# A change to a kernel

A Trainium2 kernel in raw Bass. Each change is traced through the code before it is run; then its result is given, and at the end why.

## The inputs

From the reference program:

~~~python
D_MODEL = 1024
BATCH = 1
SEQ = 256
DEPTH = 2
CHUNK = 64
N_META = 16
Q_BLOCK = 128
PAD = Q_BLOCK - N_META
N_A_LAYERS = DEPTH // 2
N_B_LAYERS = DEPTH - N_A_LAYERS
RMS_EPS = 1e-6
GN_EPS = 1e-5
ROPE_THETA = 10000.0
MASK_VALUE = -1e30
RET_HEADS = 4
RET_QK_DIM = D_MODEL // RET_HEADS
RET_V_DIM = 2 * D_MODEL // RET_HEADS
RET_IN = 2 * RET_HEADS * RET_QK_DIM + 2 * RET_HEADS * RET_V_DIM
MLA_HEADS = 8
MLA_NOPE = 128
MLA_ROPE = 64
MLA_V = 128
MLA_Q_RANK = 768
MLA_KV_RANK = 512
FFN_HIDDEN = ((8 * D_MODEL + 3 * 256 - 1) // (3 * 256)) * 256
DEPTH_2 = 1
H_A = 8
HD_A = 64
W_A = H_A * HD_A
MOBA_BLOCK = 256
MOBA_TOPK = 3
Q_CHUNK = 64
NUM_BUCKETS = 32
MAX_EXACT = NUM_BUCKETS // 2
MAX_DISTANCE = 128
H_B = 4
HD_B = 128
W_B = H_B * HD_B
CONV_K = 4
DN_CHUNK = 64
N_GROUPS = 4
EXPERTS_PER_GROUP = 8
TOPK_IN_GROUP = 2
D_FF_EXPERT = 256
D_IN = 3 * W_A + 4 * W_B + 2 * H_B + 2 * D_MODEL
N_MOD = 6
EPS = 1e-6
NEG = -1e30
_drawn_inputs = setup_inputs
def setup_inputs(seed=0):
    out = dict(first_inputs(seed))
    for name, value in second_inputs(seed + 1).items():
        if name != "x":
            out[name + "_2"] = value
    return out
def setup_inputs(seed=0):
    import zlib
    import numpy as np
    out = dict(_drawn_inputs(seed))
    spreads = {}
    factors = {'norm_mix_g': 3.749,
     'norm_ffn_g': 4.391,
     'ret_gn_g': 8.0,
     'mla_norm_kv_g': 8.0,
     'mla_kv_a_norm_g': 8.0,
     'mla_q_a_norm_g': 8.0,
     'rel_bias_2': 3.152,
     'final_norm_w_2': 7.78,
     'norm1_w_2': 8.0,
     'norm2_w_2': 4.781,
     'b_mod_2': 3.458,
     'onorm_w_2': 8.0,
     'b_rg_2': 8.0,
     'b_re_2': 23.304}
    for name, (base, spread) in spreads.items():
        noise = np.random.default_rng([zlib.crc32(name.encode()), seed]).standard_normal(out[name].shape)
        drawn = base * np.exp(spread * noise) if base else spread * noise
        out[name] = jnp.asarray(drawn.astype(out[name].dtype))
    for name, factor in factors.items():
        out[name] = (out[name] * factor).astype(out[name].dtype)
    return out
~~~

## The kernel

This version passes the check below. Parts that the changes do not touch are left out, as marked.

~~~python
import numpy as np
import concourse.bass as bass
from concourse import mybir
from concourse.alu_op_type import AluOpType as ALU
from contextlib import ExitStack
F32 = mybir.dt.float32
F32R = mybir.dt.float32r
I32 = mybir.dt.int32
ACT = mybir.ActivationFunctionType
AX = mybir.AxisListType
D = 1024
KD = 8
NMETA = 16
NX = 256
# ... lines 15 to 19 left out
CW = CH * 128
# ... lines 21 to 24 left out
def dense_plan():
# ... lines 26 to 64 left out
    first = {"z": 24, "g": 28, "q": 0, "k": 4}
# ... lines 66 to 81 left out
    at, out = 0, {}
# ... lines 83 to 106 left out
class Queue:
# ... lines 108 to 110 left out
        for tok in after:
# ... lines 112 to 117 left out
    def wait_one(self, sem, n):
        self.clock = max(self.clock, WHEN.get((sem.name, n), 0.0) + 0.08)
        if self.seen.get(sem.name, 0) < n:
# ... lines 121 to 151 left out
    def load(self, slot, out, in_, *after):
        self.n[slot] += 16
        sem, n = self.sems[slot], self.n[slot]
        self.queue.silent(lambda e: e.dma_start(out, in_).then_inc(sem, 16), *after)
        self.busy[0] = max(self.busy[0], self.queue.clock + 1.0) + width(out) * out.shape[0] * 4 / 360e3
        WHEN[sem.name, n] = self.busy[0] + 1.5
        return sem, n
# ... lines 159 to 162 left out
class Program:
# ... lines 164 to 168 left out
        self.bank = [ctx.enter_context(nc.psum_tensor(f"bank{i}", [128, 512], F32)) for i in range(8)]
# ... lines 170 to 175 left out
    def place(self, name, free, at, dtype=F32):
        size = 4
        for n in free:
            size *= n
        assert at % 32 == 0 and at >= SB0 and at + size <= SB1, (name, at, size)
        t = self.nc.alloc_sbuf_tensor_at(name, [128] + list(free), dtype, offset=at)
        return t, (at + size + 31) // 32 * 32
# ... lines 183 to 187 left out
    def now(self):
        return [(q.sem, q.count) for q in (self.pe, self.act, self.dve, self.pool)]
    def mm(self, out, lhsT, rhs, start, stop, *after, last=False):
        f = lambda e: e.matmul(out, lhsT, rhs, start=start, stop=stop)
        n, rows = width(out), out.shape[0]
        if rhs.dtype == F32R:
            cost = max(0.107, n * 0.000425)
        else:
            cost = max(0.213, n * 0.0017) * (1.0 if rows > 64 or n < 256 else 0.52 if rows > 32 else 0.27)
        return self.pe.do(f, *after, cost=cost) if last else self.pe.silent(f, *after, cost=cost)
# ... lines 198 to 200 left out
    def a(self, out, in_, func, *after, scale=1.0, bias=None, accum=None):
        kw = {"scale": scale}
        if bias is not None:
            kw["bias"] = bias
        if accum is not None:
            kw["accum_out"] = accum
        self.table(func)
        return self.act.do(lambda e: e.activation(out, in_, func, **kw), *after,
                           cost=0.1 + width(out) * 0.00083 + 0.09 * (bias is not None) + 0.09 * (not isinstance(scale, float)))
# ... lines 210 to 214 left out
    def tt(self, q, out, x, y, op, *after):
        cost = 0.15 + width(out) * 0.0021 if q is self.pool else 0.065 + width(out) * 0.00104
        return q.do(lambda e: e.tensor_tensor(out, x, y, op), *after, cost=cost)
    def stt(self, q, out, x, s, y, op0, op1, *after):
        return q.do(lambda e: e.scalar_tensor_tensor(out=out, in0=x, scalar=s, in1=y, op0=op0, op1=op1), *after,
                    cost=0.065 + min(width(out), 64) * 0.001 + width(out) * 0.00104)
# ... lines 221 to 259 left out
        for _ in range(STEPS[self.phase]):
# ... lines 261 to 270 left out
        while any(v for k, v in self.lanes.items() if k not in but):
# ... lines 272 to 302 left out
    def first(self):
# ... lines 304 to 325 left out
        hi = self.whi[c % NHI][:, 128 * t:128 * t + 128]
        lo = self.wlo[c % NLO][:, 128 * t:128 * t + 128]
        out = self.bank[bank][:, 0:n]
        ready = self.lo_done[(c, t // 8) if self.tile_at > 3 else "first"]
# ... lines 330 to 332 left out
        last = last or t == CH - 1
        tok = self.mm(out, lo, xhi, False, stop, last=last)
# ... lines 335 to 378 left out
    def groups(self, banks, n, x, done, at=None):
# ... lines 380 to 394 left out
    def split(self, hi, lo, x, *after, q=None, g=None):
# ... lines 396 to 401 left out
    def cut(self, parts, k, hi, lo, x, *after, g=None, then=None):
        t = self.a(hi, x, ACT.Copy, *after, scale=1.0 if g is None else g)
        def rest():
            yield t
            if g is None:
                u = self.tt(self.dve, lo, x, hi.bitcast(F32), ALU.subtract, t)
            else:
                u = self.stt(self.dve, lo, x, g, hi.bitcast(F32), ALU.mult, ALU.subtract, t)
            parts[k] = (hi, lo, u)
            if then:
                then(u)
# ... lines 413 to 415 left out
        self.p, self.acc, self.sq, self.n, self.count, self.eps = p, acc, sq, n, count, eps
        self.k, self.last = 0, None
    def add(self, x, *after):
        p, n = self.p, self.n
        if self.k == 0:
            self.last = self.read = p.tt(p.pool, self.acc[:, 0:n], x, x, ALU.mult, *after)
        else:
            s = self.read = p.tt(p.pool, self.sq[:, 0:n], x, x, ALU.mult, *after, self.last)
            self.last = p.tt(p.pool, self.acc[:, 0:n], self.acc[:, 0:n], self.sq[:, 0:n], ALU.add, s)
        self.k += 1
# ... lines 426 to 471 left out
def layer0(p):
    io, dve, pool, bank, free = p.io, p.dve, p.pool, p.bank, p.bank_free
    at = p.scratch
    both = []
# ... lines 476 to 481 left out
    vraw, at = p.place("vraw", [4, NT], at)
    vh, at = p.place("vtokh", [3, 512], at, F32R)
    vl, at = p.place("vtokl", [3, 512], at, F32R)
    Ph, at = p.place("PTh", [NDEC], at, F32R)
    Pl, at = p.place("PTl", [NDEC], at, F32R)
    sg, at = p.place("sg", [4, NT], at)
    on, at = p.place("on", [3, 512], at)
    zt, at = p.place("zt0", [NT], at)
# ... lines 490 to 494 left out
    sq, _ = p.place("sq0", [NT], at)
    zh, at = p.place("zh", [16, NT], at, F32R)
    zl, at = p.place("zl", [16, NT], at, F32R)
# ... lines 498 to 518 left out
    x, R, acc = p.xa, p.R, p.acc
# ... lines 520 to 522 left out
    norm = Norm(p, p.acc, p.sq, NT, D, 1e-6)
    xs = []
# ... lines 525 to 539 left out
        p.acc_free = done
# ... lines 541 to 561 left out
        free[banks[0]], free[banks[1]] = [c], [d]
# ... lines 563 to 566 left out
    def attention(hd, box):
# ... lines 568 to 590 left out
        free[4], free[5] = [pt[0]], [pt[1], pt[2]]
# ... lines 592 to 637 left out
        for i, (a, b) in enumerate(TILES):
            u = p.a(on[0:b - a, i, :], bank[ob[i]][0:b - a, :], ACT.Identity, t, z_done,
                    scale=rs[0:b - a, 1, i:i + 1], bias=rs[0:b - a, 3, i:i + 1])
# ... lines 641 to 659 left out
        box = {"v": [None] * 4, "g": [None] * 4}
# ... lines 661 to 695 left out
    xs, norm = residual(p, zs, NT, 0, [(p.xa, "norm_ffn0", 0)])
    p.drain("lo")
    return xs[0], norm
def residual(p, x, n, c0, nexts):
    norm = Norm(p, p.acc, p.sq, n, D, 1e-6)
    xs = [Parts(KD, "lo") for _ in nexts]
    def evac(m, b, tok):
        hm = p.h[:, m, c0:c0 + n]
# ... lines 704 to 706 left out
        for i, ((hi, lo), g, skip) in enumerate(nexts):
# ... lines 708 to 714 left out
def ffn(p, xs, norm, n, c0, nexts, at):
    dve, pool, bank, free = p.dve, p.pool, p.bank, p.bank_free
    layer = p.layer
    th, at = p.place(f"th{layer}", [KH, n], at, F32R)
    tl, at = p.place(f"tl{layer}", [KH, n], at, F32R)
    m1, at = p.place(f"m1_{layer}", [2, n], at)
    m3, at = p.place(f"m3_{layer}", [2, n], at)
    s1, at = p.place(f"s1_{layer}", [2, n], at)
    tp, at = p.place(f"tp{layer}", [2, n], at)
    R = p.R[:, 0:n]
    ts = [None] * KH
    box = {}
# ... lines 727 to 751 left out
    if nexts is None:
# ... lines 753 to 755 left out
        p.acc_free = [p.acc_free]
        sh = p.shift()
        xs, xd, na, nb = final_residual(p, ts)
        p.need(lambda: xs[0], "lo")
        xs[0] = (xs[0][0], xs[0][1], [xs[0][2], sh])
# ... lines 761 to 766 left out
def layer1(p, xq, xkv, norm):
    io, dve, pool, bank, free = p.io, p.dve, p.pool, p.bank, p.bank_free
    at = p.scratch
    ckvh, at = p.place("ckvh", [4, NT], at, F32R)
    ckvl, at = p.place("ckvl", [4, NT], at, F32R)
    cqh, at = p.place("cqh", [6, NX], at, F32R)
    cql, at = p.place("cql", [6, NX], at, F32R)
    ct, at = p.place("ct", [2, NT], at)
    kn, at = p.place("kn", [8, NT], at)
    kr, at = p.place("kr", [NT], at)
    xr, at = p.place("xr", [NT], at)
    yr, at = p.place("yr", [2, NT], at)
    vr = ct
    vt, at = p.place("vt", [3, 1024], at)
    qn, at = p.place("qn", [8, NX], at)
    qr, at = p.place("qr", [4, NX], at)
    R2, at = p.place("R2", [NT], at)
    sm, at = p.place("sm", [2, 416], at)
    ex, at = p.place("ex", [2, 416], at)
    mx, at = p.place("mx", [2, 8], at)
    pt1, at = p.place("pt1", [2, 384], at)
    pt0, _ = p.place("pt0", [2, NX], p.acc2_at)
# ... lines 789 to 792 left out
    tab, at = p.place("tab", [NTAB], at)
# ... lines 794 to 798 left out
    R = p.R
    box = {}
# ... lines 801 to 814 left out
        free[b] = [t]
# ... lines 816 to 823 left out
        free[b] = [t]
# ... lines 825 to 848 left out
        free[b] = [t]
# ... lines 850 to 859 left out
    def values():
        for half in range(2):
            for hh in range(4):
# ... lines 863 to 871 left out
                if hh == 3:
                    p.need(lambda: ("R2", "col") in box, "norm")
                    for i, (a, b) in enumerate(TILES):
                        u = p.a(vt[0:b - a, i, 512 * half:512 * half + 512], bank[4 + i][0:b - a, :], ACT.Copy,
                                box[f"vt{i}"], box["R2", "col"][1],
                                scale=box["R2", "col"][0][0:b - a, i:i + 1])
# ... lines 878 to 886 left out
        free[b] = [vin[h]]
# ... lines 888 to 910 left out
        free[b] = [tm[1]]
# ... lines 912 to 932 left out
        free[6], free[7] = [a1], [a0]
# ... lines 934 to 942 left out
        free[b] = [w]
# ... lines 944 to 967 left out
    xs, norm = residual(p, os_, NX, NMETA, [(p.xa, "norm_ffn1", 0)])
# ... lines 969 to 977 left out
        self.out, at = p.place("msb", [512], at)
        self.ring = Ring(p.sp, [p.sem(f"s_wm{i}") for i in range(4)])
        self.inn, self.free, self.summed = {}, {}, None
        self.turned, self.hurry = 0, False
    def load(self, i):
        if i < self.limit and i not in self.inn:
            r, k = divmod(i, 8)
            c = r % 2 * (CW // 2)
            self.inn[i] = self.ring.load(i % 4, self.bufs[i % 4][:, :], self.p.io["wm"][r // 2 * 8 + k][:, c:c + CW // 2],
                                         self.free.get(i - 4), self.p.scratch_free)
# ... lines 988 to 995 left out
        bank = p.bank[7]
# ... lines 997 to 1039 left out
    rb, at = p.place("rb", [8 + 768], at)
    row, at = p.place("brow", [384], at)
# ... lines 1042 to 1052 left out
def final_residual(p, ts):
    n = NX
    na, nb = Norm(p, p.acc, p.sq, n, D, 1e-6), Norm(p, p.acc2, p.sq2, n, D, 1e-6)
    xs, xd = Parts(KD, "lo"), [None] * KD
    hi, lo = p.xd
    def evac(m, b, tok):
        hm = p.h[:, m, NMETA:NT]
# ... lines 1060 to 1075 left out
    hi, lo = p.xd
# ... lines 1077 to 1088 left out
def block2(p, xs, xd, na, nb, ex):
    io, dve, pool, bank, free = p.io, p.dve, p.pool, p.bank, p.bank_free
# ... lines 1091 to 1095 left out
    kq, at = p.place("kq", [8, NX], at)
    vf_at = at
    vf, at = p.place("vf", [4, NX], at)
    c0 = at
    pad, at = p.place("pad", [8, 260], at)
    rr, at = p.place("rr", [2 * NX], at)
    sd, at = p.place("convt", [4, NX], at)
# ... lines 1103 to 1108 left out
    eg, at = p.place("eg", [2, 512], at)
    qa, at = p.place("qa", [4, NX], at)
    ka, at = p.place("ka", [4, NX], at)
    zs, at = p.place("zs", [4, NX], at)
    tk, at = p.place("tk", [24, 8], at)
    mx, at = p.place("mxa", [2, 8], at)
    end_at = at
    cst, at = p.place("cst3", [256], at)
    ss, at = p.place("ss", [2, NX], at)
    vat, _ = p.place("vat", [2, 512], p.acc2_at)
# ... lines 1119 to 1126 left out
    yah, _ = p.place("yah", [4, NX], eg_at, F32R)
    yal, _ = p.place("yal", [4, NX], end_at, F32R)
    oT, _ = p.place("oT", [4, NX], s0)
    oss, _ = p.place("oss", [2, 2, NX], s0 + 4096)
    ybh, _ = p.place("ybh", [4, NX], s0 + 12288, F32R)
    ybl, _ = p.place("ybl", [4, NX], s0 + 8192, F32R)
    bas, _ = p.place("bas", [NX], p.xa_at + 16 * NX * 4)
    gates, _ = p.place("gates", [16, NX], p.xa_at)
# ... lines 1135 to 1145 left out
    box = {}
    R, Rp = rr[:, 0:NX], rr[:, NX:2 * NX]
    def factors():
        yield lambda: [na.last, nb.last] if nb.k == KD else None
        o = bank[7]
        for i, acc in enumerate((p.acc2, p.acc2, p.acc, p.acc)):
            d = p.mm(o[:, i:i + 1], acc[:, 128 * (i % 2):128 * (i % 2) + 128], p.ones[:, 0:1], True, True, na.last,
                     nb.last, free[7] if i == 0 else None, last=i == 3)
        p.acc_free = d
# ... lines 1155 to 1158 left out
        free[7] = [b]
        a = p.stt(dve, v[:, 0:2], v[:, 2:4], 1e-6, v[:, 0:2], ALU.mult, ALU.add, a, b)
# ... lines 1161 to 1165 left out
        box["RR"] = p.cp(dve, Rp, o[:, 0:NX], d, start)
        box["R"] = p.cp(dve, R, o[:, NX:2 * NX])
        free[7] = [box["R"]]
    p.spawn("norm", factors())
# ... lines 1170 to 1173 left out
    zero = p.fill(pool, pad[:, :, 0:3], 0.0, start)
    done = [0]
    def convolve(kind, i, e, x, c):
# ... lines 1177 to 1179 left out
        u = pad[:, e, :]
        out = vf[:, i, :] if kind == 2 else kq[:, 4 * kind + i, :]
        yield [x, t.get(("sd", s))]
        if c is not None:
            x = p.a(u[:, 3:3 + NX], u[:, 3:3 + NX], ACT.Identity, x, bias=c)
        y = p.a(out, u[:, 0:NX], ACT.Copy, x, start, scale=w(0))
        z = p.tt(pool, sd[:, s, :], u[:, 1:1 + NX], w(1).to_broadcast([128, NX]), ALU.mult, x, t.get(("sd", s)), start)
        z = p.tt(pool, out, out, sd[:, s, :], ALU.add, y, z)
        yield z
        z = p.stt(dve, out, u[:, 2:2 + NX], w(2), out, ALU.mult, ALU.add, z)
        z = t["pad", e] = p.stt(dve, out, u[:, 3:3 + NX], w(3), out, ALU.mult, ALU.add, z)
        y = p.a(sd[:, s, :], out, ACT.Tanh, z, scale=0.5)
        yield y
        z = p.stt(dve, out, sd[:, s, :], 1.0, out, ALU.add, ALU.mult, y, start)
# ... lines 1194 to 1196 left out
    def evac_conv(kind, i, b, tok, first=False):
        e, n = turn[0] % 8, turn[0]
        turn[0] += 1
        if first:
            p.need(lambda: "RR" in box, "norm")
        p.need(lambda: done[0] >= n - 7, "conv0", "conv1", "conv2", "conv3")
        out = pad[:, e, 3:3 + NX]
        if first:
            c = tk[:, 20, n:n + 1]
            x = p.cp(dve, c, bank[b][:, NX:NX + 1], tok, start)
            y = p.tt(dve, out, bank[b][:, 0:NX], Rp, ALU.mult, tok, box["RR"], zero, t.get(("pad", e)))
            free[b] = [y]
            x = [x, y]
        else:
            x = p.a(out, bank[b][:, 0:NX], ACT.Copy, tok, zero, t.get(("pad", e)))
            free[b] = [x]
            c = None
        p.spawn("conv%d" % (e % 4), convolve(kind, i, e, x, c))
# ... lines 1215 to 1219 left out
    p.groups([0, 1, 2, 3], NX + 2, xs, [lambda b, tok, i=i: evac_conv(0, i, b, tok, True) for i in range(4)])
    h1 = Parts(KD, "h10", "h11", "h12", "h13")
    tmp, _ = p.place("h1tmp", [4, NX], s0)
    def materialise(k):
        i = k % 4
        yield lambda: [box["RR"], xd[k]] if "RR" in box and xd[k] else None
        after = [xd[k], box.get(("sf", i)), start, box["RR"]]
        if i % 2:
            x = p.stt(dve, tmp[:, i, :], p.h[:, k, NMETA:NT], p.a1[:, k:k + 1], Rp, ALU.mult, ALU.mult, *after)
# ... lines 1229 to 1231 left out
            y = p.stt(dve, h1l[:, k, :], tmp[:, i, :], p.modc[:, k:k + 1], h1h[:, k, :].bitcast(F32), ALU.add,
                      ALU.subtract, y)
        else:
            x = p.tt(pool, tmp[:, i, :], p.h[:, k, NMETA:NT], Rp, ALU.mult, *after)
            yield x
            y = p.ts(dve, tmp[:, i, :], tmp[:, i, :], p.a1[:, k:k + 1], p.modc[:, k:k + 1], ALU.mult, ALU.add, x)
            y = p.a(h1h[:, k, :], tmp[:, i, :], ACT.Copy, y)
            yield y
            y = p.tt(dve, h1l[:, k, :], tmp[:, i, :], h1h[:, k, :].bitcast(F32), ALU.subtract, y)
        box["x", k], box["sf", i] = x, y
        h1[k] = (h1h[:, k, :], h1l[:, k, :], y)
    for k in range(KD):
        p.spawn("h1%d" % (k % 4), materialise(k))
    p.later = {"conv%d" % i: LATE for i in range(4)}
    for i in range(4):
        p.group((4, 5, 0, 1)[i], NX + 2, xs, lambda b, tok: evac_conv(2, i, b, tok, True))
    p.phase, p.later = 5, {}
    x = p.a(wbah[:, :], wba[:, :], ACT.Copy, win)
    tw = p.tt(dve, wbal[:, :], wba[:, :], wbah[:, :].bitcast(F32), ALU.subtract, x)
    p.group(2, NX, h1, lambda b, tok: evac_conv(1, 0, b, tok))
    p.group(3, NX, h1, lambda b, tok: evac_conv(1, 1, b, tok))
    out = bank[0][0:8, 0:NX]
    for k in range(KD):
        hi, lo, tok = p.wanted(h1, k)
# ... lines 1256 to 1258 left out
    x = p.a(bas[0:8, :], out, ACT.Copy, x)
    free[0] = [x]
    box["ba"] = x
    p.group(1, NX, h1, lambda b, tok: evac_conv(1, 2, b, tok))
    p.group(2, NX, h1, lambda b, tok: evac_conv(1, 3, b, tok))
# ... lines 1264 to 1270 left out
    def evac_z(i, b, tok):
        z = p.a(zs[:, i, :], bank[b][:, 0:NX], ACT.Tanh, tok, start, scale=0.5)
        t["z", i] = p.stt(dve, zs[:, i, :], zs[:, i, :], 1.0, bank[b][:, 0:NX], ALU.add, ALU.mult, z)
        free[b] = [t["z", i]]
    gt, dn = {}, {}
    def evac_gate(i, b, tok):
        gt[i] = p.a(gates[:, i, :], bank[b][:, 0:NX], ACT.Tanh, tok, scale=0.5)
        free[b] = [gt[i]]
# ... lines 1279 to 1284 left out
    def evac_qk(key, dst, b, tok):
        dn[key] = free[b] = p.a(dst, bank[b][:, 0:NX], ACT.Copy, tok, start)
        free[b] = [dn[key]]
    def evac_va(i, b, tok):
        dn["v", i] = p.a(vat[:, i, :], bank[b][:, :], ACT.Copy, tok, p.acc_free, box["R"], start)
        free[b] = [dn["v", i]]
    evacs = {"z": evac_z, "g": evac_gate, "q": lambda i, b, tok: evac_qk(("q", i), qa[:, i, :], b, tok),
             "k": lambda i, b, tok: evac_qk(("k", i), ka[:, i, :], b, tok)}
    for j, c in enumerate(ORDER):
        if c == "v":
            p.wide([n[0] % 4, (n[0] + 1) % 4], h1, evac_va)
            n[0] += 2
        else:
            i = ORDER[:j].count(c)
            tile(h1, lambda b, tok: evacs[c](i, b, tok))
    mh, bt = p.place("mh", [8, NX], p.xb_at, F32R)
    ml, bt = p.place("ml", [8, NX], bt, F32R)
    half, ms = {}, Parts(8, "ms")
    def evac_b(i, b, tok):
        if all(ya):
            gone = p.now()
            while ex.load(("moba",), *gone):
                pass
        g = gates[:, 8 + i, :]
        half[i] = p.stt(dve, g, g, 1.0, bank[b][:, 0:NX], ALU.add, ALU.mult, tok, gt[8 + i])
        free[b] = [half[i]]
# ... lines 1311 to 1313 left out
        free[b] = [x]
# ... lines 1315 to 1325 left out
        ms[i] = (mh[:, i, :], ml[:, i, :], x)
# ... lines 1327 to 1330 left out
    p.drain("ms")
    p.acc_free = p.now()
    return ms
def moba(p, e, d, qa, ka, vat, bias, biases, sm, mx, pt, yah, yal, ya, dn):
    dve, bank, free = p.dve, p.bank, p.bank_free
# ... lines 1336 to 1341 left out
    def load(hp, *after):
        if hp < 4:
            i = 2 * (hp % 2) + e
            src = bass.AP(tensor=p.io["skew"].tensor, offset=127 + (2 * hp + e) * 128 * 385, ap=[[384, 128], [1, 256]])
            got[hp] = biases.load(i, bias[i][:, :], src, p.skewed, *after)
# ... lines 1347 to 1359 left out
        free[b] = [tm[1]]
# ... lines 1361 to 1377 left out
        free[b] = [ev]
# ... lines 1379 to 1384 left out
        free[b] = [w]
# ... lines 1386 to 1394 left out
class Delta:
# ... lines 1396 to 1400 left out
    def scalars(self):
        p, m, t = self.p, self.m, self.t
        dve, pool, bank, free, tk = p.dve, p.pool, p.bank, p.bank_free, m["tk"]
# ... lines 1404 to 1413 left out
        free[7] = [a2]
# ... lines 1415 to 1439 left out
        x0 = p.cp(dve, tk[:, 12:15, :].rearrange("p a c -> p (a c)"), bank[7][:, 0:24], x)
        x1 = p.cp(dve, tk[:, 15, :], bank[6][:, 0:8])
        free[7], free[6] = [x0], [x1]
# ... lines 1443 to 1452 left out
        dve, pool, bank, free = p.dve, p.pool, p.bank, p.bank_free
# ... lines 1454 to 1500 left out
        dve, bank, free = p.dve, p.bank, p.bank_free
# ... lines 1502 to 1512 left out
        free[b] = [t["kd", i]]
# ... lines 1514 to 1519 left out
        free[b] = [t["vb", i]]
    def matrices(self, i):
        p, m, t = self.p, self.m, self.t
        dve, pool, bank, free = p.dve, p.pool, p.bank, p.bank_free
# ... lines 1524 to 1548 left out
        free[b4] = [b_]
        b_ = p.a(PT[:, i, :, :], PT[:, i, :, :], ACT.Exp, b_)
        a = p.tt(dve, m["N"][:, i, :, :], four(bank[b6][:, :]), DD, ALU.mult, a, y, p.scratch_free)
        free[b6] = [a]
# ... lines 1553 to 1560 left out
        free[b6] = [t["PT", i]]
# ... lines 1562 to 1565 left out
        free[b4] = [z]
# ... lines 1567 to 1569 left out
        dve, pool, bank, free = p.dve, p.pool, p.bank, p.bank_free
        N, T, Tt, Y, Bm = (m[n][:, i, :, :] for n in ("N", "T", "Tt", "Y", "Bm"))
        b4, b6 = 4 + i, 6 + i
        at = lambda b, h: bank[b][:, 128 * h:128 * h + 128]
# ... lines 1574 to 1580 left out
        free[b4] = [b]
# ... lines 1582 to 1608 left out
        free[b4] = [t["U", i]]
        t["w", i] = p.cp(dve, Bm, four(bank[b6][:, :]), y)
        free[b6] = [t["w", i]]
    def scan(self):
        p, m, t = self.p, self.m, self.t
        dve, pool, bank, free = p.dve, p.pool, p.bank, p.bank_free
# ... lines 1615 to 1656 left out
    def output(self, pr):
        p, m, t = self.p, self.m, self.t
        dve, pool, bank, free = p.dve, p.pool, p.bank, p.bank_free
# ... lines 1660 to 1663 left out
        s = p.a(s2, bank[b][:, :].rearrange("p (h n) -> p h n", h=2), ACT.Square, self.scanned)
# ... lines 1665 to 1668 left out
        y = p.a(oq[:, 4 + 2 * pr:6 + 2 * pr, :], bank[b4][:, :].rearrange("p (h n) -> p h n", h=2), ACT.Copy, x)
        free[b4] = [y]
        yield y
        dd = []
        for e in range(2):
            h = 2 * pr + e
            d = p.stt(dve, oT[:, h, :], bank[b][:, 256 * e:256 * e + 256], p.g("onorm"), oq[:, 4 + h, :], ALU.mult,
# ... lines 1676 to 1678 left out
        for e in range(2):
            h, hi, lo = 2 * pr + e, m["ybh"][:, 2 * pr + e, :], m["ybl"][:, 2 * pr + e, :]
            yield dd[e]
            x = p.a(hi, oT[:, h, :], ACT.Copy, dd[e])
            yield x
            self.yb[h] = (hi, lo, p.tt(dve, lo, oT[:, h, :], hi.bitcast(F32), ALU.subtract, x))
def router_in(p):
    p.wr, _ = p.place("wr6", [288], p.rv_at)
    p.c6, _ = p.place("c6", [200], p.xa_at + 16384)
    def load(after):
        ring = Ring(p.sp, [p.sem("s_wr"), p.sem("s_c6")])
        p.wr_in = ring.load(0, p.wr[:, :], p.io["wr"], after)
        p.c_in = ring.load(1, p.c6[:, :], p.io["cst6"], after)
    p.router_in = load
ALL = ("moba", "yb", "up", "split", "ms", "out")
class Experts:
    def __init__(self, p):
        self.p = p
    def memory(self):
        p = self.p
        F, A = p.scratch, SB0
# ... lines 1700 to 1704 left out
        self.x2tok, F = p.place("x2tok", [2, 1024], F)
        self.rt, F = p.place("rt6", [RTW], F)
        self.xr, _ = p.place("xr6", [4, NX], p.acc2_at)
# ... lines 1708 to 1710 left out
        for i in range(NRAW):
            raw = (p.nchunk + i) % NRAW
            t, _ = p.place(f"we{10 + raw}", [CW], A + raw * CW * 4)
            slots.append((t, "split"))
        A += NRAW * CW * 4
        at = p.xa_at
        for i in range(2):
            t, at = p.place(f"we{8 + i}", [CW], at)
            slots.append((t, "ms"))
        first = A
# ... lines 1721 to 1724 left out
        self.hi, A = p.place("tokhi", [2, 1024], A, F32R)
        self.lo, A = p.place("toklo", [2, 1024], A, F32R)
        self.XT, A = p.place("XT", [KD, 256], A)
        self.S, A = p.place("S6", [2, 2, 256], A, F32R)
        self.SW, end = p.place("SW6", [2, 2, 128], p.acc2_at)
        self.C, end = p.place("C6", [2, NX], end, F32R)
        assert end <= p.rv_at
        self.a_, A = p.place("a6", [2, 256], A)
        self.sg, A = p.place("sg6", [2, 256], A)
        self.aT, A = p.place("aT6", [2, 256], A)
        self.xs, _ = p.place("xs6", [1024], A)
        self.yg, _ = p.place("yg6", [1024], A)
        self.yh, A = p.place("yh6", [1024], A, F32R)
        self.yl, A = p.place("yl6", [1024], A, F32R)
        self.g2r, A = p.place("g2r", [1024], A)
        while A + CW * 4 <= p.xa_at:
            t, A = p.place(f"we{len(slots)}", [CW], A)
            slots.append((t, "out"))
        self.x3, at = p.place("x3", [2, 1024], first)
# ... lines 1744 to 1751 left out
    def load(self, kinds, *after):
        n = len(self.slots)
        if self.next >= 96:
            return False
        s = self.next % n
        if self.slots[s][1] not in kinds:
            return False
        p, i = self.p, self.next
        self.inn[i] = self.ring.load(s, self.slots[s][0][:, :], p.io["we"][self.seq[i]],
                                     self.used[i - n] if i >= n else None, *after)
        self.next += 1
        return True
    def project(self, ms):
        p = self.p
        io, dve, pool, bank, free = p.io, p.dve, p.pool, p.bank, p.bank_free
        up = p.now()
# ... lines 1768 to 1772 left out
        while self.load(("moba", "yb", "up"), *up):
            pass
        chunks = list(range(p.nchunk - NRAW, p.nchunk))
        def split():
            while chunks and (chunks[0], 1) in p.lo_done and self.load(("split",), p.lo_done[chunks[0], 1]):
                chunks.pop(0)
        split()
        norm = Norm(p, p.acc, p.sq, NX, D, 1e-6)
        tr = {}
        wr = self.wr
        def column(k, xt, x):
            for t in range(2):
                a = p.tr(bank[4 + t][:, 128 * (k % 4):128 * (k % 4) + 128], p.h[:, k, NMETA + 128 * t:
                         NMETA + 128 * t + 128], p.ident, xt, free[4 + t] if k % 4 == 0 else None, last=k % 4 == 3)
                if k % 4 == 3:
                    c = p.a(self.x2tok[:, t, 512 * (k // 4):512 * (k // 4) + 512], bank[4 + t][:, :], ACT.Copy, a,
# ... lines 1789 to 1794 left out
                                 free[6 + t] if k == 0 else None, last=t == 1)
        todo = []
        def evac(m, b, tok):
            hm = p.h[:, m, NMETA:NT]
            t = p.stt(dve, hm, bank[b][:, 0:NX], p.g1h[:, m:m + 1], hm, ALU.mult, ALU.add, tok, p.xx[m])
            free[b] = [t]
            norm.add(hm, t, p.acc_free)
            x = p.ts(dve, self.xr[:, m % 4, :], hm, p.a2[:, m:m + 1], None, ALU.mult, None, t, tr.get(m % 4), *up)
            todo.append((m, t, x))
        for k in range(KD):
            x = p.mm(bank[7][:, 0:36], p.modc[:, 24 + k:25 + k].to_broadcast([128, 128]), wr[:, 36 * k:36 * k + 36],
                     k == 0, k == 7, wr_in, free[7] if k == 0 else None, last=k == 7)
        self.cb = p.tt(dve, v("cb"), bank[7][:, 0:36], p.g("b_r"), ALU.add, x, *up)
        free[7] = [self.cb]
        p.groups([0, 1, 2, 3], NX, ms, [lambda b, tok, m=m: evac(m, b, tok) for m in range(4)])
        gone = p.now()
        for m in range(4, 8):
            split()
            while self.load(("ms",), *gone):
                pass
            while len(todo) > 3:
                column(*todo.pop(0))
            p.group(m % 4, NX, ms, lambda b, tok: evac(m, b, tok))
            while len(todo) > 1:
                column(*todo.pop(0))
        while todo:
            column(*todo.pop(0))
        self.logit = tr[3]
        self.norm = norm
        while self.load(("split", "ms", "out"), *p.now()[:3], norm.last):
            if self.next >= len(self.slots):
                break
    def route(self):
        p, v = self.p, self.v
        dve, pool, bank, free = p.dve, p.pool, p.bank, p.bank_free
        L = self.rt
        off = R6OFF
        s2 = lambda name, n: v(name).rearrange("p (t n) -> p t n", t=2)
        red = lambda out, x, op, *after: dve.do(lambda e: e.tensor_reduce(out, x, AX.X, op), *after)
        for t in range(2):
            a = p.mm(bank[4][:, t:t + 1], p.acc[:, 128 * t:128 * t + 128], p.ones[:, 0:1], True, True,
                     self.norm.last, free[4] if t == 0 else None, last=t == 1)
        a = p.ts(dve, v("v4"), bank[4][:, 0:2], 1.0 / D, 1e-6, ALU.mult, ALU.add, a)
        free[4] = [a]
        a = r4 = rsqrt(p, v("r4"), v("v4"), v("t4"), a)
        r = [v("r4")[:, t:t + 1] for t in range(2)]
        h0 = p.a(self.hi[:, 0, :], self.x2tok[:, 0, :], ACT.Copy, a, self.tok, scale=r[0])
        x1 = p.a(self.xs[:, :], self.x2tok[:, 1, :], ACT.Copy, scale=r[1])
        h1 = p.a(self.hi[:, 1, :], self.xs[:, :], ACT.Copy, x1)
        l1 = p.tt(pool, self.lo[:, 1, :], self.xs[:, :], self.hi[:, 1, :].bitcast(F32), ALU.subtract, h1)
        for k in range(KD):
            b = k // 4
            x = p.mm(bank[b][:, 128 * (k % 4):128 * (k % 4) + 128],
                     p.modc[:, 40 + k:41 + k].to_broadcast([128, 128]), p.ident, True, True,
                     free[b] if k % 4 == 0 else None, last=k % 4 == 3)
            if k % 4 == 3:
                self.g2 = p.a(self.g2r[:, 512 * b:512 * b + 512], bank[b][:, :], ACT.Copy, x)
                free[b] = [self.g2]
        lg = s2("L", 36)
        for t in range(2):
            a = p.stt(dve, lg[:, t, :], bank[6 + t][:, 0:36], v("r4")[:, t:t + 1], v("cb"), ALU.mult, ALU.add, a,
# ... lines 1856 to 1864 left out
        def groups():
# ... lines 1866 to 1869 left out
            b = p.stt(dve, s2("tmp4", 4), s2("tmp4", 4), -100.0, iota4, ALU.mult, ALU.add, b, self.c_in)
# ... lines 1871 to 1875 left out
        def first(oh, x, mx, a):
# ... lines 1877 to 1880 left out
            t = p.stt(dve, flat("tmp"), flat("tmp"), -100.0, iota8, ALU.mult, ALU.add, t, self.c_in)
# ... lines 1882 to 1885 left out
        oh1 = first("oh1", le, "m1", a)
        next(side, None)
        x = p.stt(dve, wide("sel"), wide("oh1"), -3e38, le, ALU.mult, ALU.add, oh1)
        m2 = first("oh2", wide("sel"), "m2", x)
# ... lines 1890 to 1893 left out
        st = self.c6[:, 72:200]
        p.mm(bank[4][:, 0:64], st, M, True, False, tM, free[4])
        x = p.mm(bank[4][:, 32:64], p.ones, M[:, 0:32], False, True, last=True)
        p.mm(bank[5][:, 0:32], p.ones, M[:, 0:32], True, False, free[5])
        y = p.mm(bank[5][:, 0:32], p.ones, M[:, 32:64], False, True, last=True)
        a = p.ts(dve, v("pos"), M, -1000.0, 1000.0, ALU.mult, ALU.add, tM)
        l0 = p.stt(dve, self.lo[:, 0, :], self.x2tok[:, 0, :], r[0], self.hi[:, 0, :].bitcast(F32), ALU.mult,
                   ALU.subtract, h0)
        self.pos = p.tt(dve, v("pos"), v("pos"), bank[4][:, 0:64], ALU.add, a, x)
        free[4] = [self.pos]
        self.split = [l0, l1]
        def weights():
            a = p.tt(dve, s2("ge", 4), g, bc("gm", 4), ALU.subtract, self.gm)
            d = p.tt(dve, v("m2"), v("m2"), v("m1"), ALU.subtract, m2)
# ... lines 1908 to 1918 left out
            a = p.tt(dve, v("oh1"), v("oh1"), v("oh2"), ALU.add, c, b)
            self.W = p.tt(dve, wide("W"), ohg, wide("oh1"), ALU.mult, a, self.ohg)
            a = red(v("mn")[:, 0:1], bank[5][:, 0:32], ALU.max, y)
            free[5] = [a]
            self.flag = p.cp(dve, self.iflag[:, 0:1], v("mn")[:, 0:1], a)
        self.weights = weights
    def run(self):
        p, v = self.p, self.v
        dve, pool, bank, free = p.dve, p.pool, p.bank, p.bank_free
        out_done = p.now()
        iota = self.c6[:, 0:64].unsqueeze(1).to_broadcast([128, 4, 64])
        sel, xt, sw, wc = {}, {}, {}, {}
        reader = {}
        def select(q):
            i = q % 2
            for t in range(2):
                pos = v("pos")[:, 32 * t + 4 * q:32 * t + 4 * q + 4].unsqueeze(2).to_broadcast([128, 4, 64])
                a = p.tt(dve, self.S[:, i, t, :].rearrange("p (e s) -> p e s", e=4), pos, iota, ALU.is_equal,
                         self.pos, reader.get(("S", i)))
            sel[q] = a
        def gather(q, ks):
            i = q % 2
            for k in ks:
                b = self.turn() if k % 2 == 0 else self.cur
                o = bank[b][:, 256 * (k % 2):256 * (k % 2) + 256]
                for t in range(2):
                    p.mm(o, self.hi[:, t, 128 * k:128 * k + 128], self.S[:, i, t, :], t == 0, False, sel[q],
                         self.split, free[b] if k % 2 == 0 and t == 0 else None)
                    x = p.mm(o, self.lo[:, t, 128 * k:128 * k + 128], self.S[:, i, t, :], False, t == 1, last=t == 1)
                if k % 2:
                    for j in (k - 1, k):
                        o = bank[b][:, 256 * (j % 2):256 * (j % 2) + 256]
                        if j % 2:
                            y = p.ts(dve, self.XT[:, j, :], o, p.a2[:, j:j + 1], p.modc[:, 24 + j:25 + j],
                                     ALU.mult, ALU.add, x, y, reader.get("XT"))
                        else:
                            y = p.a(self.XT[:, j, :], o, ACT.Identity, x, reader.get("XT"),
                                    scale=p.a2[:, j:j + 1], bias=p.modc[:, 24 + j:25 + j])
                        xt[q, j] = y
                    free[b] = [y]
            reader["S", i] = x
        def weigh(pr):
            q, i = pr // 2, pr % 2
            for t in range(2):
                w = v("W")[:, 32 * t + 2 * pr:32 * t + 2 * pr + 2].unsqueeze(2).to_broadcast([128, 2, 64])
                s = self.S[:, q % 2, t, 128 * i:128 * i + 128].bitcast(F32).rearrange("p (e s) -> p e s", e=2)
                a = p.tt(dve, self.SW[:, i, t, :].rearrange("p (e s) -> p e s", e=2), s, w, ALU.mult, sel[q],
                         self.W, reader.get(("SW", i)))
            reader["Sw", q % 2] = a
            sw[pr] = a
        def turned(pr):
# ... lines 1970 to 1975 left out
            a = p.a(self.sg[:, i, :], bank[b][:, 0:256], ACT.Copy, x, adone.get(("a", pr - 2)),
                    accum=v("wcol")[:, i:i + 1])
            c = p.ts(dve, self.C[:, i, :], bank[b][:, 0:256], 0.0, None, ALU.is_gt, None, a, reader.get(("C", i)))
# ... lines 1979 to 1982 left out
        def up(pr):
# ... lines 1984 to 2000 left out
            a = p.stt(dve, self.a_[:, i, :], bank[b][:, 256:512], v("wcol")[:, i:i + 1], self.sg[:, i, :], ALU.mult,
                      ALU.mult, s, wc[pr][0], reader.get(("a", i)))
            free[b] = [a]
            adone[pr] = adone["a", pr] = a
        def turn_a(pr):
# ... lines 2006 to 2011 left out
            y = p.a(self.aT[:, i, :], bank[b][:, 0:256], ACT.Copy, x, reader.get(("aT", i)))
            free[b] = [y]
            adone[pr] = y
        def down(pr):
            i = pr % 2
            bs = [self.turn(), self.turn()]
            for half in range(2):
# ... lines 2019 to 2029 left out
                s = slice(512 * half, 512 * half + 512)
# ... lines 2031 to 2036 left out
                h = p.a(self.yh[:, s], bank[bs[half]][:, :], ACT.Copy, x, reader.get(("y", half)))
                l = p.tt(dve, self.yl[:, s], bank[bs[half]][:, :], self.yh[:, s].bitcast(F32), ALU.subtract, h)
# ... lines 2039 to 2041 left out
        def scatter(pr, halves=(0, 1)):
            i = pr % 2
            for half in halves:
                for t in range(2):
                    o = bank[2 * t + half][:, :]
                    c = self.C[:, i, 128 * t:128 * t + 128]
                    s = slice(512 * half, 512 * half + 512)
# ... lines 2049 to 2054 left out
        def partial():
            for half in range(2):
                for t in range(2):
                    s = slice(512 * half, 512 * half + 512)
                    b = 2 * t + half
                    a = p.tt(dve, self.x3[:, t, s], bank[b][:, :], self.g2r[:, s], ALU.mult, self.scattered, self.g2)
                    free[b] = [a]
                    self.parts = p.tt(pool, self.x3[:, t, s], self.x3[:, t, s], self.x2tok[:, t, s], ALU.add, a)
        select(0)
        self.weights()
        gather(0, range(8))
        weigh(0)
        weigh(1)
        select(1)
        up(0)
        turned(1)
        up(1)
# ... lines 2072 to 2075 left out
        for pr in range(1, 16):
# ... lines 2077 to 2093 left out
            if pr % 2 and q < 7:
                gather(q + 1, range(8))
# ... lines 2096 to 2098 left out
        self.rest()
# ... lines 2100 to 2107 left out
    def rest(self):
        p = self.p
        main = (p.pe, p.act, p.dve, p.pool, p.sp)
        names = ("pe", "act", "dve", "pool", "sp")
        ends = p.now()
        loads = list(self.inn.values())
        p.pe, p.act, p.dve, p.pool, p.sp = (Queue(p.sem("s_rest_" + n)) for n in names)
        kept = [list(f) for f in p.bank_free]
        self.dense(ends, loads)
        inner = (p.pe, p.act, p.dve, p.pool, p.sp)
        p.pe, p.act, p.dve, p.pool, p.sp = main
        p.bank_free[:] = kept
        for name, q, r in zip(names, main, inner):
            def branch(e, name=name, r=r):
                with e.If(self.count[name] > 64):
                    r.run(e)
            q.silent(branch)
    def dense(self, ends, loads):
# ... lines 2126 to 2128 left out
        h2, xs, wq = w[6], w[7], v("L")[:, 0:64]
        a = p.stt(dve, wq, v("pos"), 64.0, v("W"), ALU.is_ge, ALU.mult, *ends)
        for t in range(2):
            x = p.a(xs[:, 1024 * t:1024 * t + 1024], self.x2tok[:, t, :], ACT.Copy, *ends, scale=v("r4")[:, t:t + 1])
        for k in range(KD):
            for t in range(2):
                y = p.tr(bank[4][:, 128 * t:128 * t + 128], xs[:, 1024 * t + 128 * k:1024 * t + 128 * k + 128],
                         p.ident, x, *ends, a, last=t == 1)
            x = hd = p.a(h2[:, 256 * k:256 * k + 256], bank[4][:, 0:256], ACT.Identity, y, scale=p.a2[:, k:k + 1],
# ... lines 2138 to 2140 left out
        for pr in range(16):
            got = [ring.load(j, w[j][:, :], p.io["we"][6 * pr + j], *last, *loads) for j in range(6)]
            for e in range(2):
                for t in range(2):
# ... lines 2145 to 2150 left out
                    a = p.stt(dve, self.a_[:, 0, :], bank[4][:, 256:512], wq[:, c:c + 1], self.sg[:, 0, :],
# ... lines 2152 to 2155 left out
                    x = p.a(self.aT[:, 0, :], bank[5][:, 0:256], ACT.Copy, x)
# ... lines 2157 to 2163 left out
        for b in range(4):
            t, half = divmod(b, 2)
            s = slice(512 * half, 512 * half + 512)
# ... lines 2167 to 2174 left out
    def tail(self, ydone, c_done):
# ... lines 2176 to 2178 left out
        sq, xf = [], {}
# ... lines 2180 to 2208 left out
def program(nc, io, dump=None):
    with ExitStack() as ctx:
# ... lines 2211 to 2259 left out
        xs, norm = layer0(p)
# ... lines 2261 to 2265 left out
        xs, norm = ffn(p, xs, norm, NT, 0, [(p.xa, "norm_mix1", NMETA), (p.xb, "norm_kv", 0)], p.scratch)
# ... lines 2267 to 2269 left out
        xs, norm = layer1(p, xs[0], xs[1], norm)
# ... lines 2271 to 2274 left out
        xs, xd, na, nb = ffn(p, xs, norm, NX, NMETA, None, p.scratch)
# ... lines 2276 to 2280 left out
        ms = block2(p, xs, xd, na, nb, ex)
# ... lines 2282 to 2287 left out
        def _(e):
            p.sp.run(e)
        @block.tensor
        def _(e):
            p.pe.run(e)
        @block.scalar
        def _(e):
            p.act.run(e)
        @block.vector
        def _(e):
            p.dve.run(e)
        @block.gpsimd
        def _(e):
# ... lines 2301 to 2430 left out
~~~

## The check

Each version is built for the chip and then run in the instruction-level simulator with its race detector on. The run must end, and the outputs must be finite and agree with the reference within bounds. A version can fail by a data race, a semaphore race, a deadlock, NaN or inf, wrong values, a read of memory that it has not written, or a refusal by the build. The simulator fills memory that was never written with NaN and refuses most reads of bytes that still belong to an earlier tile.

## Change 1, to the kernel above

~~~diff
--- before.py
+++ after.py
@@ -1204,8 +1204,13 @@
         if first:
             c = tk[:, 20, n:n + 1]
             x = p.cp(dve, c, bank[b][:, NX:NX + 1], tok, start)
-            y = p.tt(dve, out, bank[b][:, 0:NX], Rp, ALU.mult, tok, box["RR"], zero, t.get(("pad", e)))
-            free[b] = [y]
+            if n in (0, 1, 2, 3):
+                y = p.a(out, bank[b][:, 0:NX], ACT.Copy, tok, zero, t.get(("pad", e)))
+                free[b] = [y]
+                y = p.tt(pool, out, out, Rp, ALU.mult, y, box["RR"])
+            else:
+                y = p.tt(dve, out, bank[b][:, 0:NX], Rp, ALU.mult, tok, box["RR"], zero, t.get(("pad", e)))
+                free[b] = [y]
             x = [x, y]
         else:
             x = p.a(out, bank[b][:, 0:NX], ACT.Copy, tok, zero, t.get(("pad", e)))
~~~

### Trace

1. The diff has one hunk, in `evac_conv`, in the `first` branch.
- For n = 0..3, the DVE multiply from PSUM into `out = pad[:, e, 3:3 + NX]` becomes an ACT copy from `bank[b][:, 0:NX]`, then an in-place Pool multiply by `Rp`.
- For those n, `free[b]` now holds the ACT token. For other n the old DVE multiply and token remain.
- The preceding `x = p.cp(dve, c, bank[b][:, NX:NX + 1], tok, start)` is unchanged. No tile, shape or slot is added.

2. Trips. `p.groups([0, 1, 2, 3], NX + 2, xs, ...)` calls `evac_conv(0, i, b, tok, True)` four times, so n = 0, 1, 2, 3 with e = n, and c is `tk[:, 20, n:n+1]`. The later loop over `(4, 5, 0, 1)` gives n = 4..7, which takes the `else`. Calls with `first` false use the untouched outer branch. The changed path therefore runs exactly four times, on banks 0 to 3 if groups pair in listed order.

3. Is the Pool operand legal? `p.tt(pool, out, out, Rp, ALU.mult, y, box["RR"])` reads `pad` and `rr`, both from `p.place`, so both in SBUF. The Trainium skill's page on PSUM forbids GpSimd any PSUM operand, and none is given. The ACT copy reads PSUM fp32 and writes SBUF fp32, which is legal. In and out of the multiply are the same elements on the same partitions. This closes.

4. Are the pad bytes ordered? The ACT copy waits `zero` and `t.get(("pad", e))`, the latter empty on the first lap. `zero` is the fill of columns 0:3, itself after `start`. The Pool multiply waits the copy and `box["RR"]`, which `p.need(lambda: "RR" in box, "norm")` has put in place. `x = [x, y]` hands both the cp token and the multiply token to `convolve`, whose first ACT op waits on `x` and reads `c` as bias. Readers of `pad` and of `c` are thus covered. Values agree too: bank times `Rp`, then plus c.

5. Who reads bank b? Take n = 0, with b = 0. DVE reads `bank[0][:, 256:257]` after `tok, start`. ACT reads `bank[0][:, 0:256]` after `tok, zero, t.get(("pad", e))`. Is there any order between the two?
- ACT's waits do not name the cp token `x`; that name goes only into `x = [x, y]` afterwards.
- The cp does not wait for ACT and is emitted first.
- `zero` is a Pool fill, independent of this cp.
- `tok` is the matmul that releases both at once.

Before the change both reads were on DVE, which the Trainium skill describes as a strict FIFO queue, so the bank had one reader engine at a time. Now two engines enter the same 2 KiB bank and all four quadrants, unordered. The PSUM page states that any two different engines on one bank and quadrant collide, ScalarE read with VectorE read included, even at disjoint columns, and that colliding readers mostly get wrong data. The columns 256 and 0:256 share one bank: 258 fp32 fit within 512. The suspicion stands.

6. Could a printed line supply that order elsewhere? The builder's queue only adds the waits passed in `after`. Other two-engine evacuations pass one token into the next: `evac_z` gives z to the `stt`; `gather` gives y to the other engine's read; `turned` has `c` wait for `a` although their outputs differ. Nothing like it is present here.

7. Is bank release still complete? `free[b] = [y]` is taken after the ACT copy, before `y` is rebound. Formerly y was a DVE op behind the cp on the same queue, so its completion covered the cp. Now the ACT token says nothing of the DVE read of column 256. The next matmul on bank 0 is in the `(4, 5, 0, 1)` loop with the same width NX + 2, so it overwrites column 256. Whether some other DVE token waited for by PE covers the cp, for instance a weight-split token, depends on lines left out. This is a second, possible fault, not certain.

8. Remaining places: `box["RR"]` is still set before Pool uses it; Pool's multiply depends on ACT and DVE work already emitted, so no cycle appears. The semaphore increments are those the queue helpers already make.

9. Ranking: first comes the unordered DVE and ACT access to the same bank for n = 0..3, with both released by the same `tok` and nothing between them. The incomplete `free[b]` ranks second. No build refusal, stale read or deadlock was found ahead of it. The forecast is a race report for a PSUM bank conflict at the first K=0 evacuations.

Verdict before the run: it fails with a data race (chance of passing: 7 in 100).

### Result

The version failed with a data race.

~~~text
PsumBankConflict: PSUM bank conflict (core 0): Activation READ(bank0) and the earlier DVE READ(bank0) both use PSUM bank 0, partitions 0-31, and nothing orders them: the earlier instruction is DVE instruction #897 and engine Activation is only synchronized with DVE instructions through #891.
Prior Instruction I-15444 : DVE TensorCopy wait:S[s_pe]>=364 out=[dt.float32@tk_208_set+160:[[192, 128], [1, 1]]] in=[dt.float32@bank0_set+256:[[512, 128], [1, 1]]]  update:S[s_dve]++1
Current Instruction I-12706 : ACT Activation wait:S[s_pool]>=215 out=[dt.float32@pad_197_set+3:[[2080, 128], [1, 256]]] in=[dt.float32@bank0_set:[[512, 128], [1, 256]], 0, 1, 0] func=ActivationFunctionType.Copy  update:S[s_act]++1
~~~

## Trying a fix

Step 5 found this fault: the earlier DVE READ is `p.cp` of column 256 (`bank0_set+256`, instruction #897), the Activation READ is the new `p.a` copy, ordered with DVE only through #891. Passing `x` to the copy orders them and also closes step 7's release, since the ACT token then implies the cp.

~~~diff
--- before.py
+++ after.py
@@ -1206,5 +1206,5 @@
             x = p.cp(dve, c, bank[b][:, NX:NX + 1], tok, start)
             if n in (0, 1, 2, 3):
-                y = p.a(out, bank[b][:, 0:NX], ACT.Copy, tok, zero, t.get(("pad", e)))
+                y = p.a(out, bank[b][:, 0:NX], ACT.Copy, tok, zero, t.get(("pad", e)), x)
                 free[b] = [y]
                 y = p.tt(pool, out, out, Rp, ALU.mult, y, box["RR"])
~~~

The ACT copy now waits for the DVE cp, so banks 0 to 3 have one reader at a time, and `free[b]` covers both reads. The cp waits only for `tok` and `start`, so no cycle appears. The Pool multiply still waits for the copy and `box["RR"]`. What remains is a fault the first one hid, such as a later user of `rr` or `pad` that relied on DVE order against the multiply; `convolve` waits for it, which makes that unlikely. Chance of passing: 88 in 100.

The patched version passed the check.

The run confirms that the copy's wait on `x` removes the conflict and that nothing behind it fails the check; the patched version was not run on a chip. The patch cures the fault and keeps the whole change. It gives up the overlap of the two reads of one bank, which the rule forbids. That the same wait was needed for `free[b]` is not shown, since no run tested it alone.

## Why change 1 failed

The deciding rule is in the message and in the Trainium skill's PSUM page: two different engines may not use one bank and quadrant at once, ScalarE read with VectorE read and disjoint columns included. Before the change both reads were on DVE, one in-order queue. By that page the fault is real on a chip if the reads overlap: an error status and mostly wrong data for the readers (not run).

The trace in hindsight. The forecast was right that a PSUM bank conflict would be reported. Step 5 decided it, by asking whether ACT's waits name the cp token. The result answers step 6's question whether an order comes from elsewhere, and bears out step 5 on `zero`: ACT's printed wait, on `s_pool`, did not bring it past the cp. Step 7's second fault, `free[b]` naming only ACT, is not settled by the message and rested on left-out lines, as it said; in the patched version the ACT token covers the cp too. Step 4's empty `t.get(("pad", e))` also assumes the unprinted start of `t`.

To carry over. When one of two accesses to a PSUM bank and quadrant moves to another engine, check that a wait, direct or through a chain of waits, orders one after the other, even for reads of disjoint columns. Check too that what the bank's next user waits for still covers both.
